# A change to a kernel

A Trainium2 kernel in raw Bass. Each change is traced through the code before it is run; then its result is given, and at the end why.

## The inputs

From the reference program:

~~~python
D_MODEL = 1024
BATCH = 1
SEQ = 1024
DEPTH = 1
GRID_W = 64
CTX_LEN = 256
N_HEADS = 8
N_KV_HEADS = 2
HEAD_DIM = 128
Q_PER_KV = N_HEADS // N_KV_HEADS
ATTN_WIDTH = N_HEADS * HEAD_DIM
KV_WIDTH = N_KV_HEADS * HEAD_DIM
WINDOW = 128
BLOCK = 128
ROPE_THETA = 10000.0
D_RNN = D_MODEL
N_LRU_BLOCKS = 16
LRU_BLOCK = D_RNN // N_LRU_BLOCKS
LRU_C = 8.0
LRU_CONV_W = 4
LRU_CONV_LEFT = 2
N_DIRS = 2
D_FF = 3 * D_MODEL
FFN_CONV_W = 3
N_MOD = 6
EPS = 1e-6
NEG_INF = -1e30
IN_SPLITS = (D_RNN, D_RNN, ATTN_WIDTH, KV_WIDTH, KV_WIDTH, D_MODEL, D_MODEL)
D_IN = sum(IN_SPLITS)
kernel_name = 'hybrid_rglru_swa_convffn_prefix_dit'
_drawn_inputs = setup_inputs
def setup_inputs(seed: int = 0) -> dict:
    key = jax.random.key(seed)
    ks = jax.random.split(key, 32)
    def nrm(k, shape, scale):
        return jax.random.normal(k, shape, jnp.float32) * scale
    u = jax.random.uniform(ks[14], (DEPTH, N_DIRS, D_RNN), jnp.float32, 0.9, 0.999)
    a0 = u ** (1.0 / LRU_C)
    return {
        'x': nrm(ks[0], (BATCH, SEQ, D_MODEL), 1.0),
        'c': nrm(ks[1], (BATCH, D_MODEL), 1.0),
        'ctx': nrm(ks[2], (BATCH, CTX_LEN, D_MODEL), 1.0),
        'c_ctx': nrm(ks[3], (D_MODEL,), 1.0),
        'w_mod': nrm(ks[4], (DEPTH, D_MODEL, N_MOD * D_MODEL), 0.5 * D_MODEL ** -0.5),
        'b_mod': nrm(ks[5], (DEPTH, N_MOD * D_MODEL), 0.02),
        'norm1_w': 1.0 + nrm(ks[6], (DEPTH, D_MODEL), 0.02),
        'w_in': nrm(ks[7], (DEPTH, D_MODEL, D_IN), D_MODEL ** -0.5),
        'lru_conv_w': nrm(ks[8], (DEPTH, LRU_CONV_W, D_RNN), LRU_CONV_W ** -0.5),
        'lru_conv_b': nrm(ks[9], (DEPTH, D_RNN), 0.02),
        'gate_a_w': nrm(ks[10], (DEPTH, N_DIRS, N_LRU_BLOCKS, LRU_BLOCK, LRU_BLOCK), LRU_BLOCK ** -0.5),
        'gate_a_b': nrm(ks[11], (DEPTH, N_DIRS, D_RNN), 0.02),
        'gate_x_w': nrm(ks[12], (DEPTH, N_DIRS, N_LRU_BLOCKS, LRU_BLOCK, LRU_BLOCK), LRU_BLOCK ** -0.5),
        'gate_x_b': nrm(ks[13], (DEPTH, N_DIRS, D_RNN), 0.02),
        'lru_lambda': jnp.log(a0) - jnp.log1p(-a0),
        'sink_logit': nrm(ks[15], (DEPTH, N_HEADS), 0.5),
        'w_o_rnn': nrm(ks[16], (DEPTH, D_RNN, D_MODEL), D_RNN ** -0.5),
        'w_o_attn': nrm(ks[17], (DEPTH, ATTN_WIDTH, D_MODEL), ATTN_WIDTH ** -0.5),
        'w_out': nrm(ks[18], (DEPTH, D_MODEL, D_MODEL), D_MODEL ** -0.5),
        'norm2_w': 1.0 + nrm(ks[19], (DEPTH, D_MODEL), 0.02),
        'w_up': nrm(ks[20], (DEPTH, D_MODEL, 2 * D_FF), D_MODEL ** -0.5),
        'ffn_conv_w': nrm(ks[21], (DEPTH, FFN_CONV_W, 2 * D_FF), FFN_CONV_W ** -0.5),
        'ffn_conv_b': nrm(ks[22], (DEPTH, 2 * D_FF), 0.02),
        'w_down': nrm(ks[23], (DEPTH, D_FF, D_MODEL), D_FF ** -0.5),
        'final_norm_w': 1.0 + nrm(ks[24], (D_MODEL,), 0.02),
    }
def setup_inputs(seed=0):
    import zlib
    import numpy as np
    out = dict(_drawn_inputs(seed))
    spreads = {}
    factors = {'ctx': 2.918,
     'norm1_w': 6.571,
     'gate_a_b': 21.744,
     'gate_x_b': 8.0,
     'sink_logit': 8.0,
     'norm2_w': 8.0,
     'ffn_conv_b': 8.0,
     'final_norm_w': 8.028}
    for name, (base, spread) in spreads.items():
        noise = np.random.default_rng([zlib.crc32(name.encode()), seed]).standard_normal(out[name].shape)
        drawn = base * np.exp(spread * noise) if base else spread * noise
        out[name] = __import__('jax').numpy.asarray(drawn.astype(out[name].dtype))
    for name, factor in factors.items():
        out[name] = (out[name] * factor).astype(out[name].dtype)
    return out
~~~

## The kernel

This version passes the check below. Parts that the changes do not touch are left out, as marked.

~~~python
import numpy as np
import concourse.bass as bass
from concourse import mybir
from contextlib import ExitStack
P = 128
D_MODEL, SEQ, CTX = 1024, 1024, 256
GRID_W, N_HEADS, HEAD_DIM, N_KV = 64, 8, 128, 2
Q_PER_KV = N_HEADS // N_KV
KV_WIDTH = N_KV * HEAD_DIM
D_FF = 3 * D_MODEL
LRU_C, N_MOD = 8.0, 6
EPS, NEG = 1e-6, -1e30
ROPE_THETA = 10000.0
KC = D_MODEL // P
# ... lines 15 to 17 left out
HALF = 512
# ... lines 19 to 25 left out
COL_R, COL_RG, COL_Q = 0, D_MODEL, 2 * D_MODEL
COL_K = 3 * D_MODEL
COL_V = COL_K + KV_WIDTH
COL_GA = COL_V + KV_WIDTH
COL_GB = COL_GA + D_MODEL
C_LAM, C_N1, C_BMOD, C_LCW, C_LCB = 0, 16, 24, 72, 104
# ... lines 32 to 38 stand in the diff
A_S1, A_S2, A_Q, A_S4, A_S5 = 15, 31, 41, 49, 65
A_ST2 = 73
def rope_tables():
    half = HEAD_DIM // 2
    inv = (np.float32(ROPE_THETA) ** (-np.arange(0, half, 2, dtype=np.float32) / np.float32(half))).astype(np.float32)
    row = np.repeat(np.arange(SEQ // GRID_W), GRID_W).astype(np.float32)
    col = np.tile(np.arange(GRID_W), SEQ // GRID_W).astype(np.float32)
    cos, sin = np.zeros((P, SEQ), np.float32), np.zeros((P, SEQ), np.float32)
    for axis, pos in enumerate((row, col)):
# ... lines 48 to 55 left out
    before = np.where(k >= q, 0.0, NEG).astype(np.float32)
    after = np.where(k <= q, 0.0, NEG).astype(np.float32)
    return np.stack([before, after], 1)
def build(nc, D, out):
    f32, f32r, bf16 = mybir.dt.float32, mybir.dt.float32r, mybir.dt.bfloat16
    ALU, ACT, AX = mybir.AluOpType, mybir.ActivationFunctionType, mybir.AxisListType
    ds = bass.ds
    mult, add, sub = ALU.mult, ALU.add, ALU.subtract
    SCALE = float(HEAD_DIM) ** -0.5
    CONST = 16512
    RING = CONST + 6144
    HX = RING + 6 * 4096
    B = HX + 65536
    at = {}
    def sb(name, off, shape, dt=f32):
        at[name] = (off, off + (2 if dt == bf16 else 4) * int(np.prod(shape[1:])))
        assert at[name][1] <= 229368, name
        return nc.alloc_sbuf_tensor_at(name, shape, dt, offset=off)
# ... lines 74 to 105 left out
    wst = [sb(f"wst{s}", RING + 4096 * s, [P, KC, P]) for s in range(2)]
    whi2 = sb("whi_both", RING + 8192, [P, 2, KC, P], f32r)
    wlo2 = sb("wlo_both", RING + 16384, [P, 2, KC, P], f32r)
    whi = [whi2[:, s, :, :] for s in range(2)]
    wlo = [wlo2[:, s, :, :] for s in range(2)]
# ... lines 111 to 133 left out
    Y = sb("Y", B, [P, KC, SEQ])
    s1 = B + 32768
    sr = [sb(f"sr{d}", s1 + 5120 * d, [P, ALL]) for d in range(2)]
    si = [sb(f"si{d}", s1 + 10240 + 5120 * d, [P, ALL]) for d in range(2)]
    aa = [sb(f"aa{d}", s1 + 20480 + 5120 * d, [P, ALL]) for d in range(2)]
    qq = [sb(f"qq{d}", s1 + 30720 + 5120 * d, [P, ALL]) for d in range(2)]
    gst = sb("gst", s1 + 40960, [P, 4, P])
    ghi = sb("ghi", s1 + 43008, [P, 4, P], f32r)
    glo = sb("glo", s1 + 45056, [P, 4, P], f32r)
    xc = [sb("xc0", s1 + 47104, [P, ALL]), sb("xc1", s1 + 62464, [P, ALL])]
    xch = sb("xch", s1 + 52224, [P, ALL], f32r)
    xcl = sb("xcl", s1 + 57344, [P, ALL], f32r)
# ... lines 146 to 151 stand in the diff
    khi = sb("khi", B + 32768, [P, N_KV, ALL], f32r)
    klo = sb("klo", B + 43008, [P, N_KV, ALL], f32r)
    vf = sb("vf", B + 53248, [P, TT, KV_WIDTH])
    vc_hi = sb("vc_hi", B + 63488, [P, CTX // P, KV_WIDTH], f32r)
    vc_lo = sb("vc_lo", B + 65536, [P, CTX // P, KV_WIDTH], f32r)
    vl_hi = sb("vl_hi", B + 67584, [P, 3, P], f32r)
# ... lines 158 to 210 left out
    ga_d = nc.dram_tensor("ga_scratch", [KC, P, SEQ], f32).ap()
    x1_d = nc.dram_tensor("x1_scratch", [KC, P, SEQ], f32).ap()
    fa_d = nc.dram_tensor("ffn_gate_scratch", [FC, P, SEQ], f32).ap()
    fv_d = nc.dram_tensor("ffn_value_scratch", [FC, P, SEQ], f32).ap()
    ctx = ExitStack()
    with ctx:
        acc = [ctx.enter_context(nc.psum_tensor(f"acc{s}", [P, SEQ], f32)) for s in range(2)]
        gp = ctx.enter_context(nc.psum_tensor("gp", [P, 4 * HALF], f32))
        names = """c_loaded c_T c_col par_loaded par_T par_col c_sig silu_ready lru_e lru_w consts_set sq_done rms_done
# ... lines 220 to 227 stand in the diff
        S = {n: ctx.enter_context(nc.semaphore(n)) for n in names}
        LATER = {
            "t_sum": ("x_scaled", 8), "t_hi": ("x_shifted", 8), "t_lo": ("raw_T", 8), "plain_full": ("xT_copied",
            8), "fac_hi_s": ("sq_done", 10), "fac_ready": ("rms_done", 10), "wsum_done": ("xn_done", 10), "up_full":
            ("xn_T", 10), "p1_done": ("modT_done", 1), "u2_done": ("modrow_done", 8), "uu_done": ("hx_hi_c", 8),
            "c22_done": ("hx_lo_c", 8), "c21_done": ("hx_hi_x", 8), "c12_done": ("hx_lo_x", 8), "c11_done":
# ... lines 234 to 243 left out
        w_loaded = [ctx.enter_context(nc.semaphore(f"w_loaded{s}")) for s in range(2)]
        xT_stored = [ctx.enter_context(nc.semaphore(f"xT_stored{s}")) for s in range(2)]
        acc_read = [ctx.enter_context(nc.semaphore(f"acc_read{s}")) for s in range(2)]
        k_swap = [ctx.enter_context(nc.semaphore(f"k_swap{s}")) for s in range(2)]
        t1_stored = [ctx.enter_context(nc.semaphore(f"t1_stored{s}")) for s in range(2)]
# ... lines 249 to 264 left out
        def full(eng, a0, per=0, i=0):
            wait(eng, S["acc_full"], a0 + 1 + per * i)
        def slot_read(eng, a0, per=0, i=0):
            wait(eng, acc_read[a0 % 2], a0 // 2 + 1 + per // 2 * i)
        def later(c, n):
            return not isinstance(c, int) or c >= n
# ... lines 271 to 326 left out
        def _(sp):
# ... lines 328 to 361 left out
            def load_w(src, n0, kc=KC, per=0, i=0):
                if n0 >= 2:
                    wait(sp, S["w_ready"], n0 - 1 + per * i)
                sp.dma_start(wst[n0 % 2][:, 0:kc, :], src).then_inc(w_loaded[n0 % 2], 16)
# ... lines 366 to 391 left out
            sp.dma_start(cosA[:, :], D["rope_cos"]).then_inc(S["rope_loaded"], 16)
            sp.dma_start(sinA[:, :], D["rope_sin"]).then_inc(S["rope_loaded"], 16)
# ... lines 394 to 401 left out
            def load_gates(c, waits):
                if waits is not None:
                    wait(sp, S["g_ready"], waits)
                for b in range(2):
                    for q, name in ((0, "gate_a_w"), (2, "gate_x_w")):
# ... lines 407 to 409 left out
                        else:
                            blk = src[:, ds(2 * c + b, 1), :, :].rearrange("k o d m -> k (o d) m")
# ... lines 412 to 414 left out
            def chunk_step(i, e, j):
                if later(i, 2):
                    load_w(col(w_in, COL_R, i), w_chunk(e, 0), per=6, i=j)
                    load_w(col(w_in, COL_GA, i), w_chunk(e, 1), per=6, i=j)
                    load_w(col(w_in, COL_RG, i), w_chunk(e, 2), per=6, i=j)
                else:
                    load_w(col(w_in, COL_R, i), W_S1 + 2)
                    load_w(col(w_in, COL_RG, i), W_S1 + 3)
                load_gates(i, i)
# ... lines 424 to 430 stand in the diff
            for m in range(2):
                load_w(col(w_or, 0, m), W_S2 + 2 + m)
            for h in range(2):
                sp.wait_ge(ga_stored[h], 16 * (KC - 2))
            with sp.Fori(1, KC // 2) as i:
                for s in range(2):
                    load_w(col(w_or, P * s, 2 * i), W_S2 + 2 + s, per=2, i=i)
# ... lines 438 to 440 left out
            full(sp, A_S2 + 9)
            sp.dma_start(cosQ[:, :], D["rope_cos"]).then_inc(S["rope_loaded"], 16)
            sp.dma_start(sinQ[:, :], D["rope_sin"]).then_inc(S["rope_loaded"], 16)
            sp.wait_ge(S["ksv_stored"], 16 * 3)
            sp.dma_start(kff[:, :, :], k_d.rearrange("h p n -> p h n")).then_inc(S["kf_load"], 16)
            sp.dma_start(vf[:, :, :], v_d).then_inc(S["kv_loaded"], 16)
# ... lines 447 to 449 left out
            def load_t1(m, s):
                sp.dma_start(t1[s][:, :], t1_d[m] if isinstance(m, int) else
                             t1_d.rearrange("k p n -> p k n")[:, ds(m, 1), :].rearrange("p o n -> p (o n)"))\
                    .then_inc(t1_loaded[s], 16)
            for s in range(2):
                load_w(col(w_in, COL_GB, s), W_S4 + 2 * s)
                load_w(col(w_oa, 0, s), W_S4 + 2 * s + 1)
                if s == 0:
                    sp.wait_ge(S["o_read"], N_KV * XT)
                    for e in range(2):
                        sp.wait_ge(t1_stored[e], 16 * KC // 2)
# ... lines 461 to 500 left out
            sp.wait_ge(S["w_ready"], W_S6 + 4)
# ... lines 502 to 509 left out
            def load_dn(n):
# ... lines 511 to 513 left out
                sp.dma_start(wst[n % 2][:, 0:PK, :], w_dn[:, PK * q:PK * (q + 1), P * m:P * (m + 1)]).then_inc(dn_loaded[n % 2], 16)
# ... lines 515 to 596 left out
        def _(pool):
            def ones_of(k):
                return ones[:, :].rearrange("p (o n) -> p o n", o=1).to_broadcast([P, k, P])
            def split_w(n0, kc=KC, last_use=None, per=0, i=0):
                s = n0 % 2
                wait(pool, w_loaded[s], 16 * (n0 // 2 + 1) + 16 * (per // 2) * i)
                if last_use is not None:
                    full(pool, last_use, per, i)
                nc.gpsimd.tensor_tensor(whi[s][:, 0:kc, :], wst[s][:, 0:kc, :], ones_of(kc), mult).then_inc(S["w_hi"], 1)
                pool.wait_ge(S["w_hi"], n0 + 1 + per * i)
                nc.gpsimd.tensor_tensor(wlo[s][:, 0:kc, :], wst[s][:, 0:kc, :], whi[s][:, 0:kc, :], sub)\
                    .then_inc(S["w_ready"], 1)
            nc.gpsimd.memset(ones[:, :], 1.0).then_inc(S["consts_set"], 1)
            nc.gpsimd.memset(epsc[:, :], EPS).then_inc(S["consts_set"], 1)
            def low_w(n):
                pool.wait_ge(S["w_hi"], n + 1)
                nc.gpsimd.tensor_tensor(wlo[n % 2][:, :, :], wst[n % 2][:, :, :], whi[n % 2][:, :, :], sub)\
                    .then_inc(S["w_ready"], 1)
# ... lines 615 to 630 left out
            def split_gates(c):
                wait(pool, S["g_loaded"], 64 * c + 64)
                if not isinstance(c, int) or c > 0:
                    wait(pool, S["gate_full"], 4 * c)
                nc.gpsimd.tensor_tensor(ghi[:, :, :], gst[:, :, :], ones_of(4), mult).then_inc(S["g_hi_s"], 1)
                pool.wait_ge(S["g_hi_s"], c + 1)
                nc.gpsimd.tensor_tensor(glo[:, :, :], gst[:, :, :], ghi[:, :, :], sub).then_inc(S["g_ready"], 1)
            def gated_input(c, e):
                pool.wait_ge(S["gate_read"], 4 * c + 3)
                nc.gpsimd.tensor_tensor(si[0][:, :], si[0][:, :], xc[e][:, :], mult).then_inc(S["ix_done"], 1)
                pool.wait_ge(S["gate_read"], 4 * c + 4)
                nc.gpsimd.tensor_tensor(si[1][:, 0:SEQ], si[1][:, 0:SEQ], xc[e][:, CTX:], mult).then_inc(S["ix_done"], 1)
                nc.gpsimd.tensor_tensor(si[1][:, SEQ:], si[1][:, SEQ:], xc[e][:, 0:CTX], mult).then_inc(S["ix_done"], 1)
            split_gates(0)
            split_w(W_S1 + 2, last_use=A_S1)
            split_w(W_S1 + 3, last_use=A_S1 + 1)
            def split_after(sem, value, n0, j):
                wait(pool, S[sem], value)
                split_w(n0, per=6, i=j)
            def chunk_step(i, e, j):
                if later(i, 2):
                    split_after("acc_full", A_S1 + 2 * i, w_chunk(e, 1), j)
                    split_after("acc_full", A_S1 + 1 + 2 * i, w_chunk(e, 2), j)
                gated_input(i - 1, 1 - e)
                split_gates(i)
                if later(i, 2):
                    split_after("ga_full", 2 * i - 2, w_chunk(e, 3), j)
                else:
                    split_w(W_S1 + 4, last_use=A_S1 + 2)
# ... lines 660 to 669 stand in the diff
                split_w(W_S2 + 3, last_use=A_S2 + 1, per=2, i=i)
            with pool.Fori(1, KC // 2) as i:
                split_w(W_Q, last_use=A_Q - 2, per=2, i=i)
                split_w(W_Q + 1, last_use=A_Q - 1, per=2, i=i)
            pool.wait_ge(S["kv_loaded"], 16)
            nc.gpsimd.tensor_scalar(vc_hi[:, :, :], vf[:, 0:2, :], 1.0, None, mult).then_inc(S["vc_s"], 1)
            pool.wait_ge(S["vc_s"], 1)
            nc.gpsimd.tensor_tensor(vc_lo[:, :, :], vf[:, 0:2, :], vc_hi[:, :, :], sub).then_inc(S["vc_s"], 1)
            def split_queries(n, kh, u):
                if not isinstance(u, int) or u > 0:
                    wait(pool, S["s_full"], 4 * u)
                cols = slice(P * n, P * n + P) if isinstance(n, int) else ds(n * P, P)
# ... lines 682 to 685 left out
                nc.gpsimd.tensor_tensor(q_lo[:, :, :], q, q_hi[:, :, :], sub).then_inc(S["q_s"], 1)
            def split_values(n, kh, u):
# ... lines 688 to 691 left out
                v = vf[:, t:t + nl, P * kh:P * (kh + 1)] if isinstance(t, int) else vf[:, ds(t, nl), P * kh:P * (kh + 1)]
# ... lines 693 to 695 left out
                nc.gpsimd.tensor_tensor(vl_lo[:, lo:3, :], v, vl_hi[:, lo:3, :], sub).then_inc(S["v_s"], 1)
# ... lines 697 to 705 left out
            def step(n, kh, u, before):
                if isinstance(u, int) and u < N_KV:
                    pool.wait_ge(S["q_rope"], Q_PER_KV * (u + 1))
# ... lines 709 to 725 left out
            for m in range(KC):
                if m < KC - 2:
                    split_w(W_S5 + m + 2, last_use=A_S5 + m)
                else:
                    split_w(W_S6 + m - (KC - 2), last_use=A_S5 + m)
                if m < KC - 1:
                    add_square(m)
            for c in range(2):
                pool.wait_ge(S["plain_full"], AT["plain_full"] + c + 1)
                split_w(W_S6 + 2 + c)
        @block.tensor
        def _(pe):
            mm = nc.tensor.matmul
            def three(out_ap, w_h, w_l, x_h, x_l, first, last):
                mm(out_ap, w_h, x_h, start=first, stop=False)
                mm(out_ap, w_h, x_l, start=False, stop=False)
                return mm(out_ap, w_l, x_h, start=False, stop=last)
            def weights(n0, per=0, i=0):
# ... lines 744 to 754 stand in the diff
                for k in range(kc):
                    if callable(paced):
                        paced(k)
                    elif paced is not None:
                        pe.wait_ge(S[paced], k + 1)
                    last = three(o, whi[s][:, k, :], wlo[s][:, k, :], x_h[:, k, HALF * h:HALF * h + width],
                                 x_l[:, k, HALF * h:HALF * h + width], k == 0, k == kc - 1)
                return last
            def product(a0, n0, x_h, x_l, kc=KC, per=0, i=0, paced=None):
                weights(n0, per, i)
                slot_free(a0, per, i)
                half(a0, n0, 0, x_h, x_l, kc, paced=paced)
                half(a0, n0, 1, x_h, x_l, kc).then_inc(S["acc_full"], 1)
            pe.wait_ge(S["c_loaded"], 16 * 3)
            nc.tensor.transpose(acc[0][:, HALF:HALF + 2 * KC], crow[:, :], ident[0:2 * KC, 0:2 * KC]).then_inc(S["c_T"], 1)
            for t in range(KC):
                pe.wait_ge(wm_loaded[t], 16)
                pe.wait_ge(S["silu_ready"], 2)
                for b in range(4):
                    last = mm(gp[0:2, HALF * b:HALF * (b + 1)], silu2[:, t, :], wmod[t][:, HALF * b:HALF * (b + 1)],
# ... lines 775 to 783 left out
                if t == 2:
# ... lines 785 to 787 left out
                    nc.tensor.transpose(acc[0][:, 256:384], prow[2][:, :], ident[:, :]).then_inc(S["par_T"], 1)
# ... lines 789 to 811 left out
            for n in range(KC):
# ... lines 813 to 815 left out
                half(A_RC + n, W_RC + n, 0, hc_hi, hc_lo, width=CTX, paced="hx_lo_c" if n == 0 else None)\
                    .then_inc(S["acc_full"], 1)
# ... lines 818 to 820 left out
            for t in range(TT):
# ... lines 822 to 831 left out
                if t % 4 == 3 or t == TT - 1:
                    last.then_inc(S["acc_full"], 1)
            for kh in range(N_KV):
                product(A_K + 2 * kh, W_K + kh, hx_hi, hx_lo)
                slot_free(A_K + 2 * kh + 1)
                half(A_K + 2 * kh + 1, W_K + kh, 0, hc_hi, hc_lo, width=CTX).then_inc(S["acc_full"], 1)
            def gate(c, q):
# ... lines 839 to 841 left out
                if not (isinstance(c, int) and c == 0 and q == 0):
                    pe.wait_ge(S["gate_read"], 4 * c + q)
# ... lines 844 to 847 left out
                last.then_inc(S["gate_full"], 1)
# ... lines 849 to 857 left out
            def merge_gate_half(i, n0, h):
                if later(i, 3) or h:
                    pe.wait_ge(S["ga_read"], 2 * i - 4 + h)
# ... lines 861 to 864 left out
            def chunk_step(i, e, j):
                n_r, n_ga, n_rg = (w_chunk(e, q) for q in range(3)) if later(i, 2) else (W_S1 + 2, None, W_S1 + 3)
                per = 6 if later(i, 2) else 0
                gate(i - 1, 0)
                weights(n_r, per, j)
                slot_free(A_S1, 2, i)
                half(A_S1, n_r, 0, hx_hi, hx_lo)
                gate(i - 1, 1)
                half(A_S1, n_r, 1, hx_hi, hx_lo).then_inc(S["acc_full"], 1)
                gate(i - 1, 2)
                if n_ga is not None:
                    weights(n_ga, per, j)
# ... lines 877 to 879 left out
                weights(n_rg, per, j)
                slot_free(A_S1 + 1, 2, i)
# ... lines 882 to 884 left out
                half(A_S1 + 1, n_rg, 1, hx_hi, hx_lo).then_inc(S["acc_full"], 1)
            pairs(pe, chunk_step)
            for j in range(2):
                gate(KC - 1, 2 * j)
                weights(W_S2 + j)
                slot_free(A_S2 + j)
# ... lines 891 to 901 stand in the diff
            pe.wait_ge(S["mask_b"], 2)
            pe.wait_ge(S["k_lo_s"], 1)
            pe.wait_ge(S["vc_s"], 2)
            def score(n, kh, u, h):
                if h == 0:
                    pe.wait_ge(S["q_s"], 2 * u + 2)
                pair = gp[:, 1024 * (h % 2):1024 * (h % 2) + 1024]
# ... lines 909 to 914 left out
                def keys(t, c, width):
                    return t[:, kh, c:c + width] if isinstance(c, int) else t[:, kh, ds(c, width)]
# ... lines 917 to 923 left out
                three(pair[:, 512:768], q_hi[:, h, :], q_lo[:, h, :], keys(khi, 0, CTX), keys(klo, 0, CTX), True, True)\
                    .then_inc(S["s_full"], 1)
# ... lines 926 to 990 left out
            half(A_S5 + 7, W_S5 + 7, 1, hx_hi, hx_lo).then_inc(S["acc_full"], 1)
# ... lines 992 to 996 left out
            for h in range(2):
                pe.wait_ge(S["sq_last"], h + 1)
                mm(stat[h], ones[:, :], sqb[:, HALF * h:HALF * (h + 1)], start=False, stop=True)\
                    .then_inc(S["acc_full" if h else "st_full"], 1)
            def plain(p, c, h):
                n0 = W_S6 + 2 * p + c
                if h == 0:
                    weights(n0)
                row = plain_row(p, c)
# ... lines 1006 to 1078 left out
        def _(act):
            def act_of(o, x, f, **kw):
                return nc.scalar.activation(o, x, f, **kw)
            act.wait_ge(S["c_col"], 1)
            act_of(sgm2[:, :], pcol[:, C_C:C_C + 2 * KC], ACT.Sigmoid).then_inc(S["c_sig"], 1)
            act.wait_ge(S["consts_set"], 2)
            def copy_raw(t):
# ... lines 1086 to 1088 left out
                act_of(xTs[t % 2][:, :, :], gp[:, SEQ:2 * SEQ].rearrange("p (k n) -> p k n", k=KC), ACT.Copy).then_inc(S["xT_copied"], 1)
# ... lines 1090 to 1106 left out
            act_of(mrow[0:2, :], gp[0:2, :], ACT.Copy).then_inc(S["modrow_copied"], 1)
            def high_w(n0, last_use=None):
                act.wait_ge(w_loaded[n0 % 2], 16 * (n0 // 2 + 1))
                if last_use is not None:
                    full(act, last_use)
                act_of(whi[n0 % 2][:, :, :], wst[n0 % 2][:, :, :], ACT.Copy).then_inc(S["w_hi"], 1)
# ... lines 1113 to 1124 left out
            for n in range(KC):
# ... lines 1126 to 1136 left out
                act_of(hx_hi[:, :, P * n:P * (n + 1)], mtmp[n % 2][:, :, :], ACT.Copy).then_inc(S["hx_hi_x"], 1)
            act.wait_ge(S["hx_lo_x"], KC)
            for j in range(3):
                full(act, A_V + j)
                nt = min(4, TT - 4 * j)
                act_of(vout[:, 4 * j:4 * j + nt, :], acc[(A_V + j) % 2][:, 0:KV_WIDTH * nt].rearrange("p (t n) -> p t n", t=nt),
                       ACT.Copy).then_inc(acc_read[(A_V + j) % 2], 1)
# ... lines 1144 to 1148 left out
            for kh in range(N_KV):
# ... lines 1150 to 1152 left out
                act_of(kf[:, :], acc[A_K % 2][:, :], ACT.Copy).then_inc(acc_read[A_K % 2], 1)
# ... lines 1154 to 1157 left out
                act_of(kout[kh][:, 0:CTX], acc[1 - A_K % 2][:, 0:CTX], ACT.Copy).then_inc(acc_read[1 - A_K % 2], 1)
# ... lines 1159 to 1161 left out
            def centre(c, e):
# ... lines 1163 to 1166 left out
                elif later(c, 2):
                    act.wait_ge(S["ix_done"], 3 * c - 3)
# ... lines 1169 to 1173 left out
                act_of(xc[e][:, 0:CTX], src, ACT.Copy).then_inc(S["xc_centre"], 1)
# ... lines 1175 to 1177 left out
            def gate_sigmoid(c, q):
                d, is_r = q % 2, q < 2
                act.wait_ge(S["gate_full"], 4 * c + q + 1)
                if not (isinstance(c, int) and c == 0):
                    act.wait_ge(S["m_done" if is_r else "b_done"], 2 * c - 1 + d)
                dst, base = (sr[d], C_GAB) if is_r else (si[d], C_GXB)
                act_of(dst[:, :], gp[:, 0:ALL], ACT.Sigmoid, bias=colat(pcol, base + KC * d, c)).then_inc(S["gate_read"], 1)
            def decays(c):
                if not (isinstance(c, int) and c == 0):
                    act.wait_ge(S["y_done"], 2 * c)
                for d in range(2):
                    act.wait_ge(S["gate_read"], 4 * c + 1 + d)
                    act_of(aa[d][:, :], sr[d][:, :], ACT.Exp, scale=colat(decay[:, 0, :], KC * d, c)).then_inc(S["ex_done"], 1)
                    act.wait_ge(S["ex_done"], 2 * c + d + 1)
                    act_of(qq[d][:, :], aa[d][:, :], ACT.Square).then_inc(S["sq2_done"], 1)
                    act_of(sr[d][:, :], sr[d][:, :], ACT.Tanh, scale=colat(decay[:, 1, :], KC * d, c)).then_inc(S["th_done"], 1)
            def roots(c):
                for d in range(2):
                    act.wait_ge(S["m_done"], 2 * c + d + 1)
                    act_of(qq[d][:, :], qq[d][:, :], ACT.Sqrt).then_inc(S["root_done"], 1)
            def gelu(c):
                full(act, A_S1 + 1, 2, c)
                dst = Y[:, c, :] if isinstance(c, int) else Y[:, ds(c, 1), :].rearrange("p o n -> p (o n)")
                act_of(dst, acc[0][:, :], ACT.Gelu_apprx_tanh).then_inc(acc_read[0], 1)
# ... lines 1202 to 1205 left out
            def merge_gate_half(i, h):
                act.wait_ge(S["ga_full"], 2 * i - 3 + h)
                if later(i, 3):
                    act.wait_ge(ga_stored[h], 16 * (i - 2))
                act_of(sgh[h][:, :], gate_bank, ACT.Sigmoid).then_inc(S["ga_read"], 1)
                act.wait_ge(S["ga_read"], 2 * i - 3 + h)
                row = ga_d[i, :, HALF * h:HALF * (h + 1)] if isinstance(i, int) else \
                    ga_d.rearrange("k p n -> p k n")[:, ds(i, 1), HALF * h:HALF * (h + 1)].rearrange("p o n -> p (o n)")
                act.dma_start(row, sgh[h][:, :]).then_inc(ga_stored[h], 16)
            def chunk_step(i, e, j):
                gate_sigmoid(i - 1, 0)
                gate_sigmoid(i - 1, 1)
                centre(i, e)
                gate_sigmoid(i - 1, 2)
                if later(i, 2):
                    merge_gate_half(i, 0)
                gate_sigmoid(i - 1, 3)
                decays(i - 1)
                roots(i - 1)
                gelu(i)
# ... lines 1226 to 1264 stand in the diff
            def query_pair(i):
                for s in range(2):
                    full(act, A_Q + s, 2, i)
                    if not (isinstance(i, int) and i == 0 and s == 0):
                        act.wait_ge(S["q_rope"], 2 * i + s)
                    e = (A_Q + s) % 2
                    act_of(qf[:, :], acc[e][:, :], ACT.Copy).then_inc(acc_read[e], 1)
                    slot_read(act, A_Q + s, 2, i)
                    for q in range(4):
                        act.dma_start(qs[32 * q:32 * q + 32, :], qf[32 * (q ^ 1):32 * (q ^ 1) + 32, :])\
                            .then_inc(S["q_swap"], 16)
            for e in range(2):
                act.wait_ge(t1_stored[e], 16 * KC // 2)
# ... lines 1278 to 1281 left out
            act_of(khi[:, :, :], kff[:, :, :], ACT.Copy).then_inc(S["k_hi_s"], 1)
            query_pair(KC // 2 - 1)
            def exp_head(n, kh, u, h):
                edge = is_edge(n)
                act.wait_ge(S["s_neg"], 4 * u + h + 1)
                if not (isinstance(u, int) and u < 2):
                    act.wait_ge(S["o_full"], u - 1)
                if isinstance(u, int) and u == 1 and h == 0:
                    act.wait_ge(S["q_rope"], N_HEADS)
# ... lines 1291 to 1293 left out
            def high_block(n, kh, u, j):
# ... lines 1295 to 1300 left out
                else:
                    act.wait_ge(S["k_lo_s"], 1)
                act_of(pt_hi[:, kb, :], pt_bank(j), ACT.Copy).then_inc(S["pt_hi_s"], 1)
# ... lines 1304 to 1350 left out
            for h in range(2):
# ... lines 1352 to 1355 left out
                part = slice(HALF * h, HALF * (h + 1))
                act_of(sqb[:, part], yq[:, KC - 1, part], ACT.Square).then_inc(S["sq_last"], 1)
            for h in range(2):
                part = slice(HALF * h, HALF * (h + 1))
# ... lines 1360 to 1363 left out
                act_of(rstd[:, part], acc[A_ST2 % 2][:, part], ACT.Sqrt, scale=1.0 / D_MODEL, bias=epsc[:, 0:1])\
                    .then_inc(acc_read[A_ST2 % 2] if h else S["st_root"], 1)
# ... lines 1366 to 1370 left out
            def block_high(blk, src, sums):
                act.wait_ge(S["t_sum"], AT["t_sum"] + sums)
                act_of(blk[0][:, :, :], src, ACT.Copy).then_inc(S["t_hi"], 1)
# ... lines 1374 to 1381 left out
            def fac_high(e, i, f):
# ... lines 1383 to 1391 left out
                act_of(fac_hi[f][:, :, :], fac_source(e, f), ACT.Copy).then_inc(S["fac_hi_s"], 1)
# ... lines 1393 to 1395 left out
            act_of(uv[:, :], plain_row(0, 1), ACT.Copy).then_inc(S["v_raw"], 1)
# ... lines 1397 to 1405 left out
            act_of(uv[:, :], plain_row(1, 1), ACT.Copy).then_inc(S["v_raw"], 1)
# ... lines 1407 to 1491 left out
        def _(dve):
# ... lines 1493 to 1504 left out
            v.tensor_copy(pcol[:, C_C:C_C + 2 * KC], acc[0][:, HALF:HALF + 2 * KC]).then_inc(S["c_col"], 1)
# ... lines 1506 to 1519 left out
            v.tensor_copy(pcol[:, 0:112], acc[0][:, 0:112]).then_inc(S["par_col"], 1)
            v.tensor_copy(pcol[:, 352:368], acc[0][:, 112:128]).then_inc(S["par_col"], 1)
            v.tensor_copy(pcol[:, 112:200], acc[0][:, 128:216]).then_inc(S["par_col"], 1)
            v.tensor_copy(pcol[:, 224:352], acc[0][:, 256:384]).then_inc(S["par_col"], 1)
# ... lines 1524 to 1554 left out
            for k in range(KC):
# ... lines 1556 to 1558 left out
                v.tensor_tensor(hc_lo[:, k, :], m, hc_hi[:, k, :], sub).then_inc(S["hx_lo_c"], 1)
# ... lines 1560 to 1603 left out
            dve.wait_ge(S["rope_loaded"], 32)
# ... lines 1605 to 1615 left out
            def split_conv(c, e):
                slot_read(dve, A_S1, 2, c)
                if not (isinstance(c, int) and c == 0):
                    dve.wait_ge(S["gate_full"], 4 * c)
                v.tensor_copy(xch[:, :], xc[e][:, :]).then_inc(S["xc_hi"], 1)
                dve.wait_ge(S["xc_hi"], c + 1)
                v.tensor_tensor(xcl[:, :], xc[e][:, :], xch[:, :], sub).then_inc(S["xc_lo"], 1)
            def radicands(c):
                for d in range(2):
                    dve.wait_ge(S["sq2_done"], 2 * c + d + 1)
                    dve.wait_ge(S["th_done"], 2 * c + d + 1)
                    v.scalar_tensor_tensor(out=qq[d][:, :], in0=qq[d][:, :], scalar=1.0, in1=sr[d][:, :], op0=add, op1=mult)\
                        .then_inc(S["m_done"], 1)
            def recur(c):
                for d in range(2):
                    dve.wait_ge(S["root_done"], 2 * c + d + 1)
                    dve.wait_ge(S["ix_done"], 3 * c + 2 * d + 1)
                    v.tensor_tensor(qq[d][:, :], qq[d][:, :], si[d][:, :], mult).then_inc(S["b_done"], 1)
                    dve.wait_ge(S["b_done"], 2 * c + d + 1)
                    whole = slice(0, ALL) if d == 0 else slice(ALL - 1, None, -1)
                    v.tensor_tensor_scan(aa[d][:, whole], aa[d][:, whole], qq[d][:, whole], 0.0, mult, add)\
                        .then_inc(S["scan_done"], 1)
                dve.wait_ge(S["scan_done"], 2 * c + 2)
                v.tensor_tensor(aa[0][:, CTX:], aa[0][:, CTX:], aa[1][:, 0:SEQ], add).then_inc(S["y_done"], 1)
                dve.wait_ge(S["y_done"], 2 * c + 1)
                slot_read(dve, A_S1 + 1, 2, c)
                v.tensor_tensor(chunk(Y, c), aa[0][:, CTX:], chunk(Y, c), mult).then_inc(S["y_done"], 1)
# ... lines 1643 to 1645 left out
            v.tensor_tensor(rest[:, :, :], gp[:, 0:8 * KC].rearrange("p (j e) -> p j e", e=2)[:, :, 0].rearrange("p (a k) -> p a k", a=4),
# ... lines 1647 to 1649 left out
                                        op0=add, op1=mult))
            def chunk_step(i, e, j):
                if later(i, 2):
                    recur(i - 2)
                convolve(i, e)
                split_conv(i, e)
# ... lines 1656 to 1670 stand in the diff
                    dve.wait_ge(t1_stored[s], 16 * i)
                else:
# ... lines 1673 to 1679 stand in the diff
                for s in range(2):
                    gated_branch(2 * i + s, s, i)
            def rotate_queries(i, meanwhile=None):
                for s in range(2):
                    h = 2 * i + s
                    slot_read(dve, A_Q + s, 2, i)
                    yh = chunk(yq, h)
                    v.tensor_tensor(yh, qf[:, :], cosQ[:, :], mult).then_inc(S["q_cos"], 1)
                    if meanwhile and s == 1:
                        meanwhile()
                    dve.wait_ge(S["q_swap"], 64 * h + 64)
                    v.tensor_tensor(qs[:, :], qs[:, :], sinQ[:, :], mult).then_inc(S["q_sin"], 1)
                    dve.wait_ge(S["q_cos"], h + 1)
# ... lines 1693 to 1700 stand in the diff
            dve.wait_ge(S["k_hi_s"], 1)
            v.tensor_tensor(klo[:, :, :], kff[:, :, :], khi[:, :, :], sub).then_inc(S["k_lo_s"], 1)
            v.tensor_copy(ident_b[:, :], ident[:, :]).then_inc(S["mask_b"], 1)
            v.tensor_copy(masks_b[:, :, :], masks[:, :, :]).then_inc(S["mask_b"], 1)
            def maxima(n, kh, u, h):
                pair = gp[:, 1024 * (h % 2):1024 * (h % 2) + 1024]
                dve.wait_ge(S["s_full"], 4 * u + h + 1)
                lo = 256 if is_edge(n) else 128
                v.reduce_max(smax[:, kh, h:h + 1], pair[:, lo:768], AX.X).then_inc(S["s_max"], 1)
                dve.wait_ge(S["s_max"], 4 * u + h + 1)
                hd = Q_PER_KV * kh + h
                v.tensor_scalar(negm[:, kh, h:h + 1], smax[:, kh, h:h + 1], -SCALE, nsink[:, hd:hd + 1], mult, ALU.min)\
                    .then_inc(S["s_neg"], 1)
            rotate_queries(KC // 2 - 1, lambda: [maxima(0, 0, 0, h) for h in range(2)])
            def denominators(n, kh, u):
                dve.wait_ge(S["s_neg"], 4 * u + 4)
# ... lines 1717 to 1753 left out
            def merge(m, s, i=0):
                slot_read(dve, A_S4 + 2 * s, 4, i)
                full(dve, A_S4 + 2 * s + 1, 4, i)
                v.tensor_tensor(sg[s][:, :], acc[0][:, :], sg[s][:, :], mult).then_inc(acc_read[0], 1)
                slot_read(dve, A_S4 + 2 * s + 1, 4, i)
                dve.wait_ge(t1_loaded[s], 16 * i + 16)
                v.tensor_tensor(chunk(yq, m), sg[s][:, :], t1[s][:, :], add).then_inc(S["merged"], 1)
# ... lines 1761 to 1772 left out
            for m in range(KC):
                slot, last = (A_S5 + m) % 2, m == KC - 1
                dve.wait_ge(xr_loaded[m % 2], 16 * (m // 2 + 1))
                for h in range(2 if last else 1):
# ... lines 1777 to 1780 left out
                    part = slice(HALF * h, HALF * (h + 1)) if last else slice(0, SEQ)
                    v.scalar_tensor_tensor(out=yq[:, m, part], in0=acc[slot][:, part], scalar=rest[:, 0, m:m + 1],
                                           in1=xres[m % 2][:, part], op0=mult, op1=add)\
                        .then_inc(S["x1_part"] if last and h == 0 else acc_read[slot], 1)
            link(v.tensor_tensor(sh_diff[:, :], rest[:, 1, KQ:], rest[:, 1, 0:KQ], sub))
            def normed(h, k):
                part = slice(HALF * h, HALF * (h + 1))
                v.scalar_tensor_tensor(out=yq[:, k, part], in0=yq[:, k, part], scalar=a2col[:, k:k + 1],
                                       in1=rstd[:, part], op0=mult, op1=mult).then_inc(S["n2_a"], 1)
            def normed_low(h, k):
                part = slice(HALF * h, HALF * (h + 1))
                x_h, x_l = x_block[(k // KQ, h)]
                dve.wait_ge(S["n2_hi"], KC * h + k + 1)
                v.scalar_tensor_tensor(out=x_l[:, k % KQ, :], in0=yq[:, k, part], scalar=rest[:, 1, k:k + 1],
                                       in1=x_h[:, k % KQ, :], op0=add, op1=sub).then_inc(S["n2_lo"], 1)
            for h in range(2):
                part = slice(HALF * h, HALF * (h + 1))
# ... lines 1798 to 1801 left out
                v.reciprocal(rstd[:, part], rstd[:, part]).then_inc(S["st_rstd"], 1)
# ... lines 1803 to 1814 left out
            for k in range(KQ):
                v.tensor_tensor(t1f[:, k, :], yq[:, k, HALF:SEQ], yq[:, k, 0:HALF], sub).then_inc(S["t_sum"], 1)
            for k in range(KQ):
                dve.wait_ge(S["t_sum"], AT["t_sum"] + k + 1)
                v.scalar_tensor_tensor(out=t2f[:, k, :], in0=yq[:, k + KQ, HALF:SEQ], scalar=rest[:, 1, k + KQ:k + KQ + 1],
                                       in1=t1f[:, k, :], op0=add, op1=sub).then_inc(S["t_sum"], 1)
# ... lines 1821 to 1825 left out
            def block_low(blk, src, count):
                dve.wait_ge(S["t_hi"], AT["t_hi"] + count)
                v.tensor_tensor(blk[1][:, :, :], src, blk[0][:, :, :], sub).then_inc(S["t_lo"], 1)
            for k in range(KQ):
                v.scalar_tensor_tensor(out=t3f[:, k, :], in0=yq[:, k + KQ, HALF:SEQ], scalar=sh_diff[:, k:k + 1],
                                       in1=yq[:, k, HALF:SEQ], op0=add, op1=sub).then_inc(S["t_sum"], 1)
# ... lines 1832 to 1843 left out
            def weight_sums(e, i):
# ... lines 1845 to 1851 left out
                v.tensor_tensor(wsum[2][:, :, :], g0, v0, sub).then_inc(S["wsum_done"], 1)
# ... lines 1853 to 2003 left out
    arrays.update(ident=np.eye(P, dtype=np.float32), masks=window_masks(), rope_cos=cos, rope_sin=sin)
# ... lines 2005 to 2009 left out
~~~

## The check

Each version is built for the chip and then run in the instruction-level simulator with its race detector on. The run must end, and the outputs must be finite and agree with the reference within bounds. A version can fail by a data race, a semaphore race, a deadlock, NaN or inf, wrong values, a read of memory that it has not written, or a refusal by the build. The simulator fills memory that was never written with NaN and refuses most reads of bytes that still belong to an earlier tile. The race detector takes semaphore waits and drains, with what follows from them, as order. Queue order serves between TensorE's matmuls and transposes, except in the row-tile case below; on another engine it does not order a compute instruction's write after an earlier compute instruction's read, whatever the distance. It also counts as data races, when nothing orders them, two engines on one PSUM bank and 32-partition quadrant, reads included; two matmuls from different row tiles of one tiling mode into one bank and quadrant; and two Pool instructions in which different Q7 cores both read or both write the same 16 partitions, the cores being counted from each operand's start partition. A wait on an engine's compute instruction covers its earlier compute instructions. Most reads of SBUF or PSUM bytes last written under another tensor's name are refused, padding included.

## Change 1, to the kernel above

~~~diff
--- before.py
+++ after.py
@@ -32,7 +32,6 @@
 C_GAB, C_GXB, C_N2, C_FCB, C_C, C_CCTX = 112, 128, 144, 152, 200, 208
 C_FCW = 224
 N_COL = C_FCW + 3 * 2 * FC
-NORM_ON_POOL = (2, 5, 7)
 W_RC, W_V, W_K = 0, 8, 10
 W_S1, W_S2, W_Q, W_S4, W_S5, W_S6 = 12, 34, 44, 52, 68, 76
 A_RC, A_V, A_K = 0, 8, 11
@@ -146,6 +145,11 @@
     sgh = [sb(f"sgh{h}", s1 + 67584 + 2048 * h, [P, HALF]) for h in range(2)]
     y_hi = sb("y_hi", B + 32768, [P, KC, SEQ], f32r)
     y_lo = sb("y_lo", B + 65536, [P, KC, SEQ], f32r)
+    r_at = [B + 106496, B + 110592, s1 + 47104, s1 + 67584, s1 + 52224, s1 + 57344, s1 + 40960, s1 + 20480]
+    r_hi = [sb(f"r_hi{k}", r_at[k], [P, SEQ], f32r) for k in range(KC)]
+    r_lo = [sb(f"r_lo{k}", B + 4096 * k, [P, SEQ], f32r) for k in range(KC)]
+    ra = [sb(f"ra{s}", s1 + 4096 * s, [P, SEQ]) for s in range(2)]
+    rt = [sb(f"rt{s}", s1 + 10240 + 4096 * s, [P, SEQ]) for s in range(2)]
     sg = [sb(f"sg{s}", B + 98304 + 4096 * s, [P, SEQ]) for s in range(2)]
     t1 = [sb(f"t1_{s}", B + 106496 + 4096 * s, [P, SEQ]) for s in range(2)]
     yq = sb("yq", B, [P, N_HEADS, SEQ])
@@ -220,8 +224,7 @@
         xn_done raw_T xn_T xT_copied xnT_copied x_scaled x_shifted modrow_done modrow_copied modT_done
         hx_hi_c hx_lo_c hx_hi_x hx_lo_x mod_ready acc_full k_rope ksv_stored ctx_centre rest_acc rest_sum
         rest_ready w_hi w_ready g_loaded g_zero g_hi_s g_ready xc_centre xc_ready xc_hi xc_lo gate_full
-        gate_read ix_done ex_done th_done sq2_done m_done root_done b_done scan_done y_done y_hi_s y_lo_s
-        y_lo_pool q_swap q_cos q_sin q_rope kv_loaded rope_loaded k_hi_s k_lo_s vc_s s_full s_max s_neg
+        gate_read ix_done ex_done th_done sq2_done m_done root_done b_done scan_done y_done y_hi_s y_lo_s q_swap q_cos q_sin q_rope kv_loaded rope_loaded k_hi_s k_lo_s vc_s s_full s_max s_neg
         s_exp s_es s_rden n_act n_pool n_dve mask_b pt_full pt_hi_s pt_lo_s o_full o_read mg_hi mg_lo
         sqx_done ssx_done st_full st_root st_rstd x1_half x1_part sq_last n2_a n2_hi n2_lo
         z_hi_s z_lo_s merged q_s v_s x1_head x1_last f_centre f_conv f_gelu x1_loaded v_raw passed_sp passed_pool fn_loaded o_T o_sq o_rms o_done dve_link kf_load ga_full ga_read""".split()
@@ -424,7 +427,7 @@
             pairs(sp, chunk_step)
             def load_sg(m, s, i):
                 slot_read(sp, A_S2 + s, 2, i)
-                sp.dma_start(sg[s][:, :], ga_d.rearrange("k p n -> p k n")[:, ds(m, 1), :].rearrange("p o n -> p (o n)"))\
+                sp.dma_start(ra[s][:, :], ga_d.rearrange("k p n -> p k n")[:, ds(m, 1), :].rearrange("p o n -> p (o n)"))\
                     .then_inc(sg_loaded[s], 16)
             for m in range(2):
                 load_w(col(w_in, COL_GA, m), W_S2 + m)
@@ -660,10 +663,7 @@
             pairs(pool, chunk_step)
             split_w(W_S2 + 1, last_use=A_S1 + 15)
             gated_input(KC - 1, 1)
-            split_w(W_S2 + 2, last_use=A_S2)
-            for k in NORM_ON_POOL:
-                pool.wait_ge(S["y_hi_s"], k + 1)
-                nc.gpsimd.tensor_tensor(y_lo[:, k, :], Y[:, k, :], y_hi[:, k, :], sub).then_inc(S["y_lo_pool"], 1)
+            pool.wait_ge(S["w_ready"], W_S2 + 3)
             split_w(W_S2 + 3, last_use=A_S2 + 1)
             with pool.Fori(1, KC // 2 + 1) as i:
                 split_w(W_S2 + 2, last_use=A_S2, per=2, i=i)
@@ -744,11 +744,6 @@
                 pe.wait_ge(S["w_ready"], n0 + 1 + per * i)
             def slot_free(a0, per=0, i=0):
                 slot_read(pe, a0 - 2, per, i)
-            def split_by_two(by_pool, by_vector, k, h=0):
-                if k in NORM_ON_POOL:
-                    pe.wait_ge(S[by_pool], len(NORM_ON_POOL) * h + NORM_ON_POOL.index(k) + 1)
-                else:
-                    pe.wait_ge(S[by_vector], (KC - len(NORM_ON_POOL)) * h + k + 1 - sum(q < k for q in NORM_ON_POOL))
             def half(a0, n0, h, x_h, x_l, kc=KC, width=HALF, paced=None):
                 s = n0 % 2
                 o = acc[a0 % 2][:, HALF * h:HALF * h + width]
@@ -891,11 +886,35 @@
                 half(A_S2 + j, W_S2 + j, 0, hx_hi, hx_lo)
                 gate(KC - 1, 2 * j + 1)
                 half(A_S2 + j, W_S2 + j, 1, hx_hi, hx_lo).then_inc(S["acc_full"], 1)
-            product(A_S2 + 2, W_S2 + 2, y_hi, y_lo, paced=lambda k: split_by_two("y_lo_pool", "y_lo_s", k))
-            product(A_S2 + 3, W_S2 + 3, y_hi, y_lo)
+            def branch_part(row, n0, k, h):
+                part = slice(HALF * h, HALF * (h + 1))
+                return three(row[:, part], whi[n0 % 2][:, k, :], wlo[n0 % 2][:, k, :], r_hi[k][:, part], r_lo[k][:, part],
+                             k == 0, k == KC - 1)
+            first_rows = [gp[:, SEQ * m:SEQ * (m + 1)] for m in range(2)]
+            pe.wait_ge(S["gate_read"], 4 * KC)
+            pe.wait_ge(S["ga_read"], 2 * (KC - 2))
+            for m in range(2):
+                weights(W_S2 + 2 + m)
+                for k in range(KC - 1):
+                    if m == 0:
+                        pe.wait_ge(S["y_lo_s"], k + 1)
+                    for h in range(2):
+                        branch_part(first_rows[m], W_S2 + 2 + m, k, h)
+            pe.wait_ge(S["y_lo_s"], KC)
+            for m in range(2):
+                for h in range(2):
+                    last = branch_part(first_rows[m], W_S2 + 2 + m, KC - 1, h)
+                last.then_inc(S["acc_full"], 1)
+            def branch(a0, n0, i):
+                weights(n0, 2, i)
+                slot_free(a0, 2, i)
+                for h in range(2):
+                    for k in range(KC):
+                        last = branch_part(acc[a0 % 2], n0, k, h)
+                last.then_inc(S["acc_full"], 1)
             with pe.Fori(1, KC // 2) as i:
-                product(A_S2 + 2, W_S2 + 2, y_hi, y_lo, per=2, i=i)
-                product(A_S2 + 3, W_S2 + 3, y_hi, y_lo, per=2, i=i)
+                branch(A_S2 + 2, W_S2 + 2, i)
+                branch(A_S2 + 3, W_S2 + 3, i)
             with pe.Fori(0, KC // 2) as i:
                 product(A_Q, W_Q, hx_hi, hx_lo, per=2, i=i)
                 product(A_Q + 1, W_Q + 1, hx_hi, hx_lo, per=2, i=i)
@@ -1226,39 +1245,44 @@
                 if later(i, 2):
                     merge_gate_half(i, 1)
             pairs(act, chunk_step)
-            for q in range(4):
-                gate_sigmoid(KC - 1, q)
-            decays(KC - 1)
-            roots(KC - 1)
             def high(dst, src, sem, c):
                 act_of(dst[:, c, :], src[:, c, :], ACT.Copy).then_inc(S[sem], 1)
+            def high_row(c):
+                act_of(r_hi[c][:, :], Y[:, c, :], ACT.Copy).then_inc(S["y_hi_s"], 1)
             def merge_gate(a0, m, s, before):
                 full(act, a0, 2, m)
                 if before is not None:
                     act.wait_ge(*before)
                 act_of(sg[s][:, :], acc[1][:, :], ACT.Sigmoid).then_inc(acc_read[1], 1)
-            act.wait_ge(S["ix_done"], 3 * KC)
+            gate_sigmoid(KC - 1, 0)
+            gate_sigmoid(KC - 1, 1)
+            act.wait_ge(S["y_done"], 2 * KC - 2)
+            high_row(0)
+            high_row(1)
+            gate_sigmoid(KC - 1, 2)
+            act.wait_ge(S["ix_done"], 3 * KC - 3)
+            high_row(2)
             for h in range(2):
                 act.wait_ge(ga_stored[h], 16 * (KC - 2))
+            high_row(3)
+            act.wait_ge(w_loaded[W_S2 % 2], 16 * ((W_S2 + 2) // 2 + 1))
+            full(act, A_S2)
+            act_of(whi[W_S2 % 2][:, :, :], wst[W_S2 % 2][:, :, :], ACT.Copy).then_inc(S["w_hi"], 1)
+            gate_sigmoid(KC - 1, 3)
+            decays(KC - 1)
+            roots(KC - 1)
+            act.wait_ge(S["m_done"], 2 * KC)
             for m in range(2):
                 full(act, A_S2 + m)
                 e = (A_S2 + m) % 2
-                act_of(sg[m][:, :], acc[e][:, :], ACT.Sigmoid).then_inc(acc_read[e], 1)
-            act.wait_ge(S["y_done"], 2 * KC - 2)
-            act.wait_ge(S["m_done"], 2 * KC)
-            for c in range(2):
-                high(y_hi, Y, "y_hi_s", c)
-            act.wait_ge(S["b_done"], 2 * KC)
-            for c in range(2, 5):
-                high(y_hi, Y, "y_hi_s", c)
+                act_of(ra[m][:, :], acc[e][:, :], ACT.Sigmoid).then_inc(acc_read[e], 1)
             act.wait_ge(S["y_done"], 2 * KC)
-            for c in range(5, KC):
-                high(y_hi, Y, "y_hi_s", c)
+            high_row(KC - 1)
             def store_t1(m, s, a0, per=0, i=0):
                 slot_read(act, a0, per, i)
                 act.dma_start(t1_d[m] if isinstance(m, int) else
                               t1_d.rearrange("k p n -> p k n")[:, ds(m, 1), :].rearrange("p o n -> p (o n)"),
-                              t1[s][:, :]).then_inc(t1_stored[s], 16)
+                              rt[s][:, :]).then_inc(t1_stored[s], 16)
             with act.Fori(0, KC // 2) as i:
                 for s in range(2):
                     store_t1(2 * i + s, s, A_S2 + 2 + s, 2, i)
@@ -1656,15 +1680,25 @@
                 radicands(i - 1)
             pairs(dve, chunk_step)
             recur(KC - 2)
+            def low_row(c):
+                dve.wait_ge(S["y_hi_s"], c + 1)
+                v.tensor_tensor(r_lo[c][:, :], Y[:, c, :], r_hi[c][:, :], sub).then_inc(S["y_lo_s"], 1)
+            dve.wait_ge(S["y_done"], 2 * KC - 2)
+            for c in range(4):
+                low_row(c)
+            dve.wait_ge(S["w_hi"], W_S2 + 3)
+            v.tensor_tensor(wlo[W_S2 % 2][:, :, :], wst[W_S2 % 2][:, :, :], whi[W_S2 % 2][:, :, :], sub).then_inc(S["w_ready"], 1)
+            dve.wait_ge(S["gate_full"], 4 * KC)
+            for c in range(4, KC - 1):
+                v.tensor_copy(r_hi[c][:, :], Y[:, c, :]).then_inc(S["y_hi_s"], 1)
+            for c in range(4, KC - 1):
+                low_row(c)
             radicands(KC - 1)
             recur(KC - 1)
+            low_row(KC - 1)
             def low(dst, src, hi, hi_sem, lo_sem, c):
                 dve.wait_ge(S[hi_sem], c + 1)
                 v.tensor_tensor(dst[:, c, :], src[:, c, :], hi[:, c, :], sub).then_inc(S[lo_sem], 1)
-            dve.wait_ge(S["y_done"], 2 * KC)
-            for c in range(KC):
-                if c not in NORM_ON_POOL:
-                    low(y_lo, Y, y_hi, "y_hi_s", "y_lo_s", c)
             def gated_branch(m, s, i=0):
                 if later(m, 2):
                     dve.wait_ge(sg_loaded[s], 16 * i)
@@ -1673,7 +1707,8 @@
                     slot_read(dve, A_S2 + s)
                 full(dve, A_S2 + 2 + s, 2, i)
                 e = (A_S2 + s) % 2
-                v.tensor_tensor(t1[s][:, :], acc[e][:, :], sg[s][:, :], mult).then_inc(acc_read[e], 1)
+                row = acc[e][:, :] if later(m, 2) else gp[:, SEQ * m:SEQ * (m + 1)]
+                v.tensor_tensor(rt[s][:, :], row, ra[s][:, :], mult).then_inc(acc_read[e], 1)
             for s in range(2):
                 gated_branch(s, s)
             with dve.Fori(1, KC // 2) as i:
@@ -1693,8 +1728,7 @@
                     dve.wait_ge(S["q_sin"], h + 1)
                     v.tensor_tensor(yh, yh, qs[:, :], add).then_inc(S["q_rope"], 1)
             dve.wait_ge(S["rope_loaded"], 64)
-            dve.wait_ge(S["y_lo_s"], KC - len(NORM_ON_POOL))
-            dve.wait_ge(S["y_lo_pool"], len(NORM_ON_POOL))
+            dve.wait_ge(S["y_lo_s"], KC)
             rotate_queries(0)
             with dve.Fori(1, KC // 2 - 1) as i:
                 rotate_queries(i)
~~~

### Trace

1. Hunks in order.
 - `NORM_ON_POOL` is removed.
 - `r_hi[k]` goes to scattered offsets, `r_lo[k]` to B+4096k, `ra` to s1 and `rt` to s1+10240.
 - Semaphore `y_lo_pool` is removed.
 - SP `load_sg` now fills `ra`.
 - Pool drops `split_w(W_S2 + 2)` and its `y_lo` rows, and gains `pool.wait_ge(S["w_ready"], W_S2 + 3)`.
 - PE drops `split_by_two`. The first two branch rows go to `gp`, the rest through `branch`.
 - ACT gets `high_row`, the high split of W_S2+2 (increments `w_hi`) and a reordered tail.
 - DVE gets `low_row`, three `r_hi` copies and the low split of W_S2+2 (increments `w_ready`).
 - `gated_branch` reads `gp` or `acc` and writes `rt`. The final wait becomes `y_lo_s` KC.

2. Bytes, relative to s1 = B+32768.
 - sr is 0..10240, si 10240..20480, aa0 20480..25600, gst 40960, ghi 43008, xc0 47104, xch 52224, xcl 57344, sgh 67584..71680.
 - r_hi0 and r_hi1 are at 73728 and 77824, the former t1 space. r_hi2 covers xc0, r_hi3 covers both sgh, r_hi4 xch, r_hi5 xcl, r_hi6 gst and ghi, r_hi7 aa0.
 - ra lies in sr and rt lies in si. r_lo[k] lies exactly on Y row k.

3. Do the r_hi writes come after the old readers?
 - Row 2 waits `ix_done` 21, so gated_input(6) has read xc0. `y_done` 14 covers DVE's earlier split_conv(6).
 - Row 3 waits `ga_stored` 96; merges i=2..7 give six stores per half, which is 96.
 - Rows 4 to 6 wait `gate_full` 32, so PE has finished with xch, xcl and ghi, and Pool had read gst before that.
 - Row 7 waits `y_done` 16, after the last read of aa0.
 These overlays are ordered.

4. Is r_lo over Y safe? `low_row(c)` waits `y_hi_s` c+1, reads Y row c and writes the same elements in place. PE later reads those bytes as r_lo, the name that wrote them. `y_hi_s` increments run ACT 1..4, DVE 5..7 (after DVE waited for 4), then ACT 8 after `y_done` 16. That count has a single order.

5. ra and rt. ACT writes `ra` after `m_done` 16, so radicands(7) has read sr. `load_sg` for i=1 waits the acc_read of A_S2+2+s, when the first gated branch has read `ra[s]`. rt overwrites si after recur(7) on DVE, which waited `ix_done`. khi, klo and vf (B+32768, B+43008, B+53248) come after t1_stored, after khi, and after A_S2+9 respectively; vf avoids ra and rt. The offsets of kff and cosQ are left out.

6. gp. PE waits `gate_read` 32 and `ga_read` 12 (six merges of two) before the four bank-sized groups. Each (m,h) has its own 2 KiB bank and opens with start at k=0, so no start clears another group. DVE reads banks 0,1 after the first acc_full increment, while the other row uses banks 2,3. The acc_full numbering stays 33, 34.

7. Could the tail deadlock? ACT's (7,2) sigmoid needs PE gate(7,2), which needs `gate_read` 30. ACT's weight split needs acc_full for A_S2 only. PE gate(7,3) needs `gate_read` 31, given before that split. DVE waits `w_hi` 37, then `gate_full` 32; both arrive. Pool waits `w_ready` 37, supplied by DVE. No cycle appears.

8. Shared counters. `w_hi` starts this tail at 35, with weights 0..34 split; Pool's chunk trips i=2..7 cover 17..34. Pool then runs `split_w(W_S2 + 1, last_use=A_S1 + 15)`, n0=35: it writes whi[1], increments to 36, waits `w_hi` >= 36, then writes wlo[1]. ACT now adds its own increment for n0=36. Is it ordered after Pool's?
 - ACT waits `w_loaded[0]` 16*19. SP issues load 36 after `w_ready` 35, meaning weight 34 is ready, not 35.
 - ACT waits `full(act, A_S2)`. That product uses `weights(W_S2)`, `w_ready` 35.
 - `gate_full` 31 comes from gate(7,2), which PE issues before `weights(W_S2 + 1)`.
 - `ix_done` 21 is gated_input(6), before split 35 on Pool. Increments 22..24 come after split 35 but ACT does not wait for them.
 - `y_done` 14 rests on the same chunk.
 None of these passes through Pool's split of 35. Before the change Pool did both 35 and 36, so Pool's own order and own waits fixed the count.

9. Consequence by numbers. Suppose load 35 or Pool is late. PE can finish A_S2 with weight 34, and ACT increments `w_hi` from 35 to 36. Pool's wait for 36 can then be met by ACT's increment while Pool's write of whi[1] is unfinished. Pool's next instruction reads whi[1], and consecutive Pool instructions give no completion order by themselves. Two increments can meet one wait.

10. The same on `w_ready`. DVE waits `w_hi` 37, which covers Pool's high split of 35 but not its low split. DVE's `w_ready` increment and Pool's for 35 are unordered, so PE's wait `w_ready` >= 36 in `weights(W_S2 + 1)` can be met by DVE's increment, before wlo[1] exists. SP's `load_w` of W_S2+3 waits 36 too and could overwrite wst[1] under Pool's read. The added Pool wait for 37 guards only the next split.

11. Is the usual timing enough? Pool's two passes would likely finish well inside the A_S2 product, so values could well be right. The detector counts waits and what follows from them, and no such chain exists here.

12. Ranking: the `w_hi` wait for 36 on Pool is met first, then the `w_ready` wait for 36. A data race on whi[1] or wlo[1] would be a consequence of the ambiguous wait. The forecast is a semaphore race, with overlays, PSUM and deadlock closed on the printed lines.

Verdict before the run: it fails with a semaphore race (chance of passing: 12 in 100).

### Result

The version failed with a semaphore race.

~~~text
SemaphoreRace: Activation (I-8254) increments semaphore 135:w_hi from 36 to 37 and is not ordered after Pool (I-1332)'s wait for it >= 36, which can be met by Pool (I-1330) (incremented it to 36) and also by this update: on hardware the wait may pass after either.
~~~

## Trying a fix

Steps 8 and 9 found it: Pool's increment to 36 is its high split of weight `W_S2 + 1`, and Activation's update from 36 to 37 is the added split of `W_S2 + 2`. Activation must wait for `w_hi` 36 first. Step 10's twin needs Vector to wait for `w_ready` 36.

~~~diff
--- before.py
+++ after.py
@@ -1268,4 +1268,5 @@
             act.wait_ge(w_loaded[W_S2 % 2], 16 * ((W_S2 + 2) // 2 + 1))
             full(act, A_S2)
+            act.wait_ge(S["w_hi"], W_S2 + 2)
             act_of(whi[W_S2 % 2][:, :, :], wst[W_S2 % 2][:, :, :], ACT.Copy).then_inc(S["w_hi"], 1)
             gate_sigmoid(KC - 1, 3)
@@ -1688,4 +1689,5 @@
                 low_row(c)
             dve.wait_ge(S["w_hi"], W_S2 + 3)
+            dve.wait_ge(S["w_ready"], W_S2 + 2)
             v.tensor_tensor(wlo[W_S2 % 2][:, :, :], wst[W_S2 % 2][:, :, :], whi[W_S2 % 2][:, :, :], sub).then_inc(S["w_ready"], 1)
             dve.wait_ge(S["gate_full"], 4 * KC)
~~~

Each added wait puts the update to 37 after the increment that the waits for 36 count, which suffices without ordering it after those waits. Pool reaches both counts of 36 before `gated_input(KC - 1, 1)` and needs only loads and products issued earlier, so no cycle appears. Pool's later updates to 38 follow its wait for `w_ready` 37. The remaining risk is a second fault behind this one, in the overlays or in left-out lines. Chance of passing: 80 in 100.

The patched version passed the check.

The run confirms that the two waits together clear the reported race and that nothing hidden shows behind it; it was not run on a chip. This cures the fault and keeps both moved splits. It gives up an overlap: ACT's high split and DVE's low split of weight 36 must each follow Pool's matching split of weight 35. No run tested the DVE wait alone.

## Why change 1 failed

An increment that a wait did not count is safe when it is ordered after the wait, or after the increments that the wait counted. Activation's update of `w_hi` was ordered neither after Pool's wait for 36 nor after Pool's increment that the wait counts. The message names the missing order after the wait. The second way is the checker's rule, and the patched version bears it out, because its waits order the updates only after the counted increments. Before the change Pool made these updates in its own order, each past its own earlier wait.

On a chip (not run) harm is possible if Pool is late: DVE's `w_ready` increment could let PE read an unfinished `wlo[1]`, or SP overwrite `wst[1]`. Engines order only by semaphores, per the Trainium skill's Architecture page.

The trace in hindsight. Step 8 decided it. Recounted: 19 loads on `w_loaded[0]`, `gate_full` 31, `ix_done` 21, `w_ready` 35 all hold. Step 7's "needs acc_full for A_S2 only" leaves out a wait that step 8 lists: the split also waits `w_loaded[W_S2 % 2]` at 16*19; its no-cycle finding is unaffected. Step 9's note on Pool order is broader than the skill's hazard, which concerns partitions written by a different core. Step 10's second fault was real by the code, though no message named it; the patched version closes it with its own wait. Step 11's timing is a guess. The patched version, differing by two waits, settles the overlays, `gp` groups and deadlock doubts for the checker.

To carry over. When one step of a counted sequence moves to another engine, check that its increment is ordered after every earlier wait on that counter, or after the increments which that wait counts, not merely after the data it needs.
